# A change to a kernel

A Trainium2 kernel in raw Bass. Each change is traced through the code before it is run; then its result is given, and at the end why.

## The inputs

From the reference program:

~~~python
D_MODEL = 2048
BATCH = 1
SEQ = 256
DEPTH = 2
EPS = 1e-6
POOL_WINDOWS = (2, 4, 8, 16)
POOL_GROUPS = len(POOL_WINDOWS)
POOL_WIDTH = D_MODEL // 2
POOL_GC = POOL_WIDTH // POOL_GROUPS
DSA_HEADS = 16
DSA_HEAD_DIM = 64
DSA_WIDTH = DSA_HEADS * DSA_HEAD_DIM
IDX_HEADS = 16
IDX_DIM = 64
DSA_MAX_TOPK = 256
Q_BLOCK = 128
SWA_Q_HEADS = 32
SWA_KV_HEADS = 4
SWA_HEAD_DIM = 64
SWA_WIDTH = SWA_Q_HEADS * SWA_HEAD_DIM
WINDOW = 128
NUM_BUCKETS = 32
MAX_DISTANCE = 1024
BIAS_HEADS = 32
EVEN_SPLITS = (POOL_WIDTH, POOL_WIDTH,
               DSA_WIDTH, DSA_HEAD_DIM, DSA_HEAD_DIM,
               DSA_WIDTH,
               IDX_HEADS * IDX_DIM, IDX_DIM, IDX_HEADS)
EVEN_IN = sum(EVEN_SPLITS)
EVEN_OUT_IN = POOL_WIDTH + DSA_WIDTH
ODD_SPLITS = (SWA_WIDTH, SWA_KV_HEADS * SWA_HEAD_DIM, SWA_KV_HEADS * SWA_HEAD_DIM, SWA_WIDTH)
ODD_IN = sum(ODD_SPLITS)
DEPTH_2 = 1
N_HEADS = 8
HEAD_DIM = 128
ATTN_W = N_HEADS * HEAD_DIM
MOBA_BLOCK = 256
MOBA_TOPK = 3
LRU_CONV = 4
def setup_inputs(seed=0):
    out = dict(first_inputs(seed))
    for name, value in second_inputs(seed + 1).items():
        if name != "x":
            out[name + "_2"] = value
    return out
def setup_inputs(seed=0):
    import zlib
    import numpy as np
    out = dict(_drawn_inputs(seed))
    spreads = {}
    factors = {'even_norm': 2.721,
     'even_pool_scale': 5.976,
     'even_q_gain': 8.0,
     'even_k_gain': 8.0,
     'odd_norm': 8.0,
     'odd_q_gain': 8.0,
     'odd_k_gain': 8.0,
     'odd_sinks': 8.775,
     'norm_mix_g_2': 12.13,
     'gate_b_2': 30.915,
     'rel_table_2': 200.0,
     'lru_ba_2': 200.0,
     'lru_bx_2': 200.0,
     'norm_mlp_g_2': 110.139,
     'final_g_2': 21.78,
     'lru_conv_b_2': 64.0,
     'lru_lambda_2': 26.472,
     'w_attn_o_2': 7.786,
     'lru_conv_w_2': 8.0,
     'lru_wa_2': 8.0,
     'lru_wx_2': 8.0,
     'w_lru_o_2': 8.0}
    for name, (base, spread) in spreads.items():
        noise = np.random.default_rng([zlib.crc32(name.encode()), seed]).standard_normal(out[name].shape)
        drawn = base * np.exp(spread * noise) if base else spread * noise
        out[name] = jnp.asarray(drawn.astype(out[name].dtype))
    for name, factor in factors.items():
        out[name] = (out[name] * factor).astype(out[name].dtype)
    return out
~~~

## The kernel

This version passes the check below. Parts that the changes do not touch are left out, as marked.

~~~python
import math
from contextlib import ExitStack, contextmanager
import numpy as np
import concourse.bass as bass
from concourse import mybir
F32 = mybir.dt.float32
F32R = mybir.dt.float32r
ALU = mybir.AluOpType
ACT = mybir.ActivationFunctionType
AX_X = mybir.AxisListType.X
P = 128
T = 256
D = 2048
NT = D // P
# ... lines 15 to 18 left out
SUB = 1024
AHEAD = 4
RING = 8
# ... lines 22 to 35 left out
MIX_BLOCKS = L3_BLOCKS + 24
OUT_BLOCKS = MIX_BLOCKS + 8
# ... lines 38 to 46 left out
L2_KEYS, L2_HEADS = 8, (9, 10, 12, 13)
L3_CONV, L3_GATES, L3_LRU, L3_SC = 28, 48, 59, 48
L1_OUT_TILES = (8, 9, 10, 11, 0, 1, 2, 3, 4, 5, 6, 7, 12, 13, 14, 15)
WIDE = 512
# ... lines 51 to 56 stand in the diff
                  ("pool_scale", HALF), ("dsa_q", 1), ("dsa_k", 1), ("swa_q", 1), ("swa_k", 1),
                  ("conv_w", 4 * HALF), ("conv_b", HALF), ("ba", HALF),
                  ("bx", HALF), ("lam", HALF), ("sc_w", 3 * HALF), ("sinks", SWA_HEADS)):
    SMALL[_name] = N_SMALL
    N_SMALL += _n
class Count:
    def __init__(self, sem):
        self.sem, self.base, self.i, self.step = sem, 0, None, 0
    @property
    def value(self):
        return self.base if self.i is None else self.i * self.step + self.base
    def add(self, n=1):
        self.base += n
        return self.value
@contextmanager
def loop(eng, n, steps):
    starts = [c.base for c, _ in steps]
    with eng.Fori(0, n) as i:
        for c, step in steps:
            c.i, c.step = i, step
        yield i
    for (c, step), start in zip(steps, starts):
        assert c.base == start + step, (c.sem, c.base - start, step)
        c.base, c.i = start + n * step, None
class Attention:
    def __init__(self, heads, hd, row0, at):
        self.heads, self.hd, self.row0, self.at = heads, hd, row0, at
# ... lines 84 to 104 left out
    def place(self, u, kt):
        chunk, qt, _ = self.units[u]
# ... lines 107 to 113 left out
    def high_at(self, u):
        last = u == len(self.units) - 1
# ... lines 116 to 124 left out
BEFORE = {}
# ... lines 126 to 131 left out
def build(nc, x_in, w_in, small_in_dram, tables_in, onehot_in, const_in, final_in, gate_in, out):
    n_subs = w_in.shape[0]
    bias_rows = nc.dram_tensor("bias_rows", [DSA_HEADS + SWA_HEADS + MOBA_HEADS, ROWS], F32, kind="Internal")
    place = [-(-nc.sbuf_base // 64) * 64]
    def fixed(name, shape, dt=F32):
        t = nc.alloc_sbuf_tensor_at(name, shape, dt, offset=place[0])
        place[0] += -(-4 * int(np.prod(shape[1:])) // 32) * 32
        assert place[0] <= nc.sbuf_usable_end, (name, place[0])
        return t
    def view(name, shape, offset, dt=F32):
        return nc.alloc_sbuf_tensor_at(name, shape, dt, offset=offset)
# ... lines 143 to 148 stand in the diff
        WL = view("WL", [P, RING, SUB], ring_at, F32R)
        WH = fixed("WH", [P, AHEAD, SUB], F32R)
        h_at = place[0]
        H2 = fixed("H2", [P, NT, 2, T], F32R)
        HH, HL = H2[:, :, 0, :], H2[:, :, 1, :]
        g_at = place[0]
        G2 = fixed("G2", [P, NT, 2, T], F32R)
        GH, GL = G2[:, :, 0, :], G2[:, :, 1, :]
        s_at = place[0]
        S = fixed("S", [P, 8 * HALF, T])
# ... lines 159 to 166 left out
        pts = fixed("pts", [P, 4, 512])
# ... lines 168 to 218 left out
        MIX = view("MIX", [P, 2, D], s_at)
        SG = view("SG", [P, 2, WIDE], s_at + 4 * 16 * T)
        YT = view("YT", [P, 2, WIDE], s_at + 4 * 20 * T)
        GATE_B = [view(f"GATE_B{k}", [P, D], s_at + 4 * t * T) for k, t in enumerate((24, 56, 32))]
# ... lines 223 to 233 stand in the diff
                enumerate(((DSA, unit(6)), (SWA, unit(6)), (MOBA, unit(7))))}
        GP = ctx.enter_context(nc.psum_tensor("GP", [P, 2, 4, T], F32))
        LOG = ctx.enter_context(nc.psum_tensor("LOG", [P, 2, 512], F32))
        PT = ctx.enter_context(nc.psum_tensor("PT", [P, 4, P], F32))
        OP = ctx.enter_context(nc.psum_tensor("OP", [P, 512], F32))
        def gate_sums(gate, n):
# ... lines 240 to 245 stand in the diff
        hi_ready, lo_ready, subs_used = sem("hi_ready"), sem("lo_ready"), sem("subs_used")
        highs_used = sem("highs_used")
        psum_free, lo_taken = sem("psum_free"), sem("lo_taken")
        consts_in = sem("consts_in")
        first_left = sem("first_left")
        gain_in, small_in, sq0_ready = sem("gain_in"), sem("small_in"), sem("sq0_ready")
        x_in_sem = [sem(f"x_in{k}") for k in range(4)]
        hh_ready, hl_ready = sem("hh_ready"), sem("hl_ready")
        gh_ready, gl_ready = sem("gh_ready"), sem("gl_ready")
        sq_ready, ssq_done = sem("sq_ready"), sem("ssq_done")
        var_ready, std_ready = sem("var_ready"), sem("std_ready")
        gate_ready = sem("gate_ready")
        dve_step, pool_step, act_step = sem("dve_step"), sem("pool_step"), sem("act_step")
        consts_set = sem("consts_set")
        rows_done, rows_copied, rows_stored = sem("rows_done"), sem("rows_copied"), sem("rows_stored")
        bias_in = [sem("bias_in0"), sem("bias_in1")]
        idx_ready, idx_free, relu_used = sem("idx_ready"), sem("idx_free"), sem("relu_used")
        score_ready, score_causal = sem("score_ready"), sem("score_causal")
        log_ready, log_free = sem("log_ready"), sem("log_free")
        max_ready, p_ready = sem("max_ready"), sem("p_ready")
        pt_ready, pt_taken, pv_done = sem("pt_ready"), sem("pt_taken"), sem("pv_done")
# ... lines 267 to 273 stand in the diff
        silu1, silu2, kv_head_ready = sem("silu1"), sem("silu2"), sem("kv_head_ready")
        once = {n: sem(n) for n in (
            "va_transposed", "va_taken", "ksq1", "ksq1_summed", "q1_squared", "q1_summed",
# ... lines 277 to 283 left out
        def _(sp):
            for k in range(AHEAD):
                sp.dma_start(X[:, 4 * k:4 * k + 4, :], x_in[:, 4 * k:4 * k + 4, :]).then_inc(x_in_sem[k], 16)
                sp.dma_start(RAW[:, k, :], w_in[k]).then_inc(raw_full[k], 16)
            for k in range(AHEAD, RING):
                sp.dma_start(RAW[:, k, :], w_in[k]).then_inc(raw_full[k], 16)
            with sp.Fori(1, n_subs // RING) as i:
                for k in range(RING):
                    sp.wait_ge(subs_used, RING * i + (k + 1 - RING))
                    sp.dma_start(RAW[:, k, :], w_in[RING * i + k]).then_inc(raw_full[k], 16)
            for h in range(2):
                sp.wait_ge(out_ready, 2 * h + 1)
                sp.dma_start(out[:, h, 0:2 * WIDE], Y[:, h, 0:2 * WIDE]).then_inc(out_done, 16)
                sp.wait_ge(third_ready, h + 1)
                sp.wait_ge(out_ready, 2 * h + 2)
                sp.dma_start(out[:, h, 2 * WIDE:], Y[:, h, 2 * WIDE:]).then_inc(out_done, 16)
            sp.wait_ge(out_done, 16 * 4)
        @block.tensor
        def _(pe):
            sub, blk = Count(subs_used), Count(psum_free)
# ... lines 304 to 313 left out
            def take_sub():
                pe.wait_ge(lo_ready, sub.value + 1)
                return sub.base % AHEAD, sub.base % RING
# ... lines 317 to 323 left out
            def gemm(R2, nkt=NT, k0=0, ready=None, tiles=None, tick=None, after={}, order=range(NT)):
                ps = halves_of(open_block())
                for group in [(j,) for j in range(nkt // 4)] if ready or tiles is not None else [range(nkt // 4)]:
                    for i, j in enumerate(group):
# ... lines 328 to 330 left out
                        pe.wait_ge(hi_ready, sub.value + i + 1)
                        wh = WH[:, (sub.base + i) % AHEAD].rearrange("p (k n) -> p k n", k=4)
                        for k in range(4):
                            if tiles is not None:
                                pe.wait_ge(hl_ready, tiles + 4 * j + k + 1)
# ... lines 336 to 338 left out
                        mm.then_inc(highs_used, 1)
                        if tick and j % 2:
                            tick(j // 2)
                    for j in group:
                        wl = WL[:, take_sub()[1]].rearrange("p (k n) -> p k n", k=4)
                        for k in range(4):
                            for n in range(2):
                                mm = pe.matmul(ps[:, n, 1, :], wl[:, k, n * P:(n + 1) * P],
                                               R2[:, k0 + order[4 * j + k], 0, :], start=False,
                                               stop=(4 * j + k == nkt - 1), skip_group_check=True)
                        mm.then_inc(subs_used, 1)
                        sub.add()
                        if j in after:
# ... lines 352 to 400 stand in the diff
                    if group[0] == 0:
                        places.append(halves_of(open_block()))
                    ps = places[b]
                    for i, j in enumerate(group):
                        if b == 0:
                            pe.wait_ge(gl_ready, waits[j])
                        pe.wait_ge(hi_ready, sub.value + i + 1)
                        wh = WH[:, (sub.base + i) % AHEAD].rearrange("p (k n) -> p k n", k=4)
# ... lines 409 to 412 left out
                        mm.then_inc(highs_used, 1)
                        tick(n)
                        n += 1
                    for j in group:
                        wl = WL[:, take_sub()[1]].rearrange("p (k n) -> p k n", k=4)
# ... lines 418 to 422 left out
                        mm.then_inc(subs_used, 1)
                        sub.add()
            def gemm_pair(R2, tiles, waits, tick):
                halves, n = [], 0
                for b, pairs in ((0, range(6)), (1, range(6)), (0, (6, 7)), (1, (6, 7))):
                    if pairs[0] == 0:
                        halves.append(GP[:, open_block() % 2])
                    for j in pairs:
                        if b == 0 and j % 2 == 0:
                            pe.wait_ge(gl_ready, waits[j // 2])
                        slot, low = take_sub()
                        wh = WH[:, slot].rearrange("p (k n) -> p k n", k=2)
                        wl = WL[:, low].rearrange("p (k n) -> p k n", k=2)
# ... lines 436 to 463 left out
            def attend(a, tick, q_of, k_of, v_of):
                u0, bank0, pk0, f0, _ = BEFORE[a]
                L = LBUF[a]
                for u, d, flush in reversed(a.due(tick)):
                    chunk, qt, _ = a.units[u]
# ... lines 469 to 524 left out
            def index(n):
                if n == 0:
                    pe.wait_ge(psum_free, 5)
                if n >= 2:
                    pe.wait_ge(idx_free, n)
                qt, even = [(qt, heads) for qt in (1, 0) for heads in index_banks(qt)][n]
                nk = P * (qt + 1)
                for m, h0 in enumerate(even):
                    for b in range(2):
                        h, r = h0 + b, slice(HD * b, HD * b + HD)
                        mm = pe.matmul(LOG[:, b, m * nk:(m + 1) * nk],
                                       S[r, h // 2, qt * P:(qt + 1) * P], IKT[r, 0:nk],
                                       start=True, stop=True, skip_group_check=True)
                        if m == len(even) - 1:
                            mm.then_inc(idx_ready, 1)
# ... lines 540 to 635 left out
            def lru_gates(half):
# ... lines 637 to 642 left out
                slot, low = take_sub()
# ... lines 644 to 674 left out
            def turn(n):
                transposes([X[:, 4 * (n // 2) + k, (n % 2) * P:(n % 2 + 1) * P] for k in range(4)],
                           (psum_free, OUT_BLOCKS), xt_ready, (xt_taken, n + 1))
            turn(0)
            for n in range(1, 8):
                gemm(H2)
                turn(n)
# ... lines 682 to 691 stand in the diff
            raw = [Count(raw_full[k]) for k in range(RING)]
            var, used = Count(var_ready), Count(subs_used)
            rounds = [(sub, 16), (blk, 4), (used, 16)] + [(c, 16 * 2) for c in raw]
            def splits(n, tick=None):
                for j in range(n):
                    slot, full = sub.base % AHEAD, sub.base % RING
                    act.wait_ge(raw_full[full], raw[full].add(16))
                    if sub.i is not None or sub.base >= AHEAD:
                        act.wait_ge(highs_used, sub.value - (AHEAD - 1))
                        act.wait_ge(lo_ready, sub.value - (AHEAD - 1))
                    act.activation(WH[:, slot], RAW[:, full], ACT.Copy).then_inc(hi_ready, 1)
                    sub.add()
                    if tick:
                        tick(j)
            def block_splits(tick=None, subs=4):
                if tick:
                    for j in range(2):
                        tick(j)
                        splits(2)
                    for j in range(2, 4):
                        tick(j)
                else:
                    splits(subs)
                leave_low(subs)
            def leave_low(subs):
                act.wait_ge(subs_used, used.add(subs))
                if blk.base:
                    act.wait_ge(psum_free, blk.value)
                blk.add()
                act.activation(LO[:, :, :], halves_of(blk.base - 1)[:, :, 1, :], ACT.Copy).then_inc(lo_taken, 1)
            def wide_splits(n, tick=None):
                splits(n, tick)
                used.add(n)
                blk.add()
            def root(src, dst):
                act.wait_ge(var_ready, var.add())
                act.activation(dst, src, ACT.Sqrt).then_inc(std_ready, 1)
            def token_root():
                root(TF[:, 0:T], TF[:, T:])
            def h_hi(gain, t0, n, ready):
                act.wait_ge(*ready)
                for k in range(n):
                    act.activation(HH[:, bass.ds(t0 + k, 1), :], X[:, bass.ds(t0 + k, 1), :], ACT.Copy,
                                   scale=small[:, bass.ds(t0 + (SMALL[gain] + k), 1)]).then_inc(hh_ready, 1)
# ... lines 736 to 748 left out
            def paired_residual_blocks(gain, tick):
                wide_splits(14, tick)
                first = (psum_free, blk.value)
# ... lines 752 to 976 left out
            def gates():
                act.wait_ge(psum_free, blk.value)
# ... lines 979 to 990 left out
            def hidden_hi(t0):
                act.wait_ge(psum_free, blk.value)
                act.activation(GH[:, bass.ds(t0, 2), :], UT, ACT.Square)
                act.activation(UU, UT, ACT.Square).then_inc(gh_ready, 1)
            def take_turned(n):
                q, h = n // 2, n % 2
# ... lines 997 to 1036 stand in the diff
            hh, gh, gr, steps_n = Count(hh_ready), Count(gh_ready), Count(gate_ready), Count(dve_step)
            std, lo = Count(std_ready), Count(lo_taken)
            adds = [(sub, 16), (used, 16), (blk, 4), (steps_n, 4)]
            rounds = adds + [(lo, 4)]
            def splits(n, tick=None):
                for j in range(n):
                    low = sub.base % RING
                    dve.wait_ge(hi_ready, sub.value + 1)
                    dve.tensor_tensor(WL[:, low], RAW[:, low], WH[:, sub.base % AHEAD].bitcast(F32), ALU.subtract)\
                       .then_inc(lo_ready, 1)
                    sub.add()
                    if tick:
                        tick(j)
            def block_splits(tick):
                tick(0)
                tick(1)
                splits(2)
                tick(2)
                splits(2)
                tick(3)
            def step(ins):
                ins.then_inc(dve_step, 1)
                dve.wait_ge(dve_step, steps_n.add())
            def block_done(n):
                dve.wait_ge(subs_used, used.add(n))
# ... lines 1062 to 1086 left out
            def token_norm(n):
                rsqrt(OP[:, 0:T], D, TF[:, 0:T], TF[:, T:], rs[:, :], (ssq_done, n + 1))
# ... lines 1089 to 1110 left out
            def add_tokens(q, half=None):
                ps = block_done(8).rearrange("p (h n) t -> p h (n t)", h=2)
                for h in range(2):
                    x = XT[:, h, bass.ds(WIDE * q, WIDE)]
                    ins = dve.tensor_tensor(x, ps[:, h], x, ALU.add)
                    if half is not None and h == 0:
                        ins.then_inc(half, 1)
                ins.then_inc(psum_free, 1)
# ... lines 1119 to 1465 left out
            def mix_block(branch, q, tick=None):
# ... lines 1467 to 1476 left out
                for h in range(2):
# ... lines 1478 to 1481 left out
                    if branch:
                        if h:
                            dve.wait_ge(psum_free, blk.value)
# ... lines 1485 to 1495 left out
            for q in range(ROUNDS):
                mix_block(2, q, lambda j: mix_lo(q - 1, j // 2 - 1) if q and j in (3, 5) else None)
            residual_blocks("g_mlp")
            def hidden(t0):
                step(whole(UT))
# ... lines 1501 to 1535 stand in the diff
                rsqrt_of(n[:, 0:1], n[:, 1:2], n[:, 2:3])
                dve.sem_inc(last_rs, 1)
                dve.tensor_scalar(Y[:, h, 0:2 * WIDE], Y[:, h, 0:2 * WIDE], n[:, 2:3], None, ALU.mult)\
# ... lines 1539 to 1558 stand in the diff
            def step(ins):
                ins.then_inc(pool_step, 1)
                pool.wait_ge(pool_step, steps_n.add())
            def squares(n, ready, groups=4):
# ... lines 1563 to 1574 left out
                pool.sem_inc(sq_ready, 1)
# ... lines 1576 to 1616 left out
            pool.sem_inc(once["pooled"], 1)
            load_biases(SWA, (0, 1))
            squares(1, lambda j: (psum_free, L1_BLOCKS - (6, 4, 2, 0)[j]))
            load_biases(SWA, range(2, 8))
            squares(2, lambda j: (psum_free, L2_BLOCKS - (5, 4, 2, 0)[j]))
            load_biases(MOBA, (0, 1))
            for k, done in enumerate(((once["lru_ready"], 1), (once["lru_ready"], 1), (gl_ready, 19))):
# ... lines 1624 to 1630 stand in the diff
    large = 16 + (np.log(np.maximum(n, 1).astype(np.float32) / np.float32(16))
                  / np.float32(math.log(max_distance / 16)) * np.float32(16)).astype(np.int32)
    return np.where(n < 16, n, np.minimum(large, 31))
def shape_constants():
    onehot = np.zeros((33, 3, ROWS), np.float32)
# ... lines 1636 to 1648 left out
def blocks(w, cols, wide=256, tiles=range(NT)):
    w = w[:, cols]
    k, n = w.shape
    w = w.reshape(k // P, P, n)[list(tiles)[:k // P]]
    per = SUB // wide
    w = w.reshape(k // (per * P), per, P, n // wide, wide).transpose(3, 0, 2, 1, 4)
    return w.reshape(-1, P, SUB)
def paired(subs):
    order = [*range(6), *range(8, 14), 6, 7, 14, 15]
# ... lines 1658 to 1663 stand in the diff
    w = f["even_w_in"]
    keys = np.concatenate([w[:, 3072:3200], w[:, 5248:5328], np.zeros((D, 48), np.float32)], axis=1)
    subs = [keys.reshape(4, 4, P, 256).transpose(0, 2, 1, 3).reshape(4, P, SUB)]
    subs += [blocks(w, r(at, 1024)) for at in (4224, 2048, 0, 3200, 1024)]
    pw = f["even_pool_w"].reshape(2, 2, 2, P, 256)
# ... lines 1669 to 1681 left out
    for k, n in enumerate(("w_attn_o_2", "w_lru_o_2", "w_sc_o_2")):
        gates = blocks(w, r(8192 + D * k, D), WIDE).reshape(4, 8, P, SUB)
        outs = blocks(f[n], r(0, D), WIDE).reshape(4, 4, P, SUB)
        subs += [np.concatenate([gates, outs], axis=1).reshape(-1, P, SUB)]
# ... lines 1686 to 1692 stand in the diff
def kernel(**a):
    import concourse.bacc as bacc
    from concourse.bass_utils import run_bass_kernel_spmd
# ... lines 1696 to 1721 left out
~~~

## The check

Each version is built for the chip and then run in the instruction-level simulator with its race detector on. The run must end, and the outputs must be finite and agree with the reference within bounds. A version can fail by a data race, a semaphore race, a deadlock, NaN or inf, wrong values, a read of memory that it has not written, or a refusal by the build. The simulator fills memory that was never written with NaN and refuses most reads of bytes that still belong to an earlier tile. The race detector takes semaphore waits and drains, with what follows from them, as order. Queue order serves between TensorE's matmuls and transposes, except in the row-tile case below; on another engine it does not order a compute instruction's write after an earlier compute instruction's read, whatever the distance. It also counts as data races, when nothing orders them, two engines on one PSUM bank and 32-partition quadrant, reads included; two matmuls from different row tiles of one tiling mode into one bank and quadrant; and two Pool instructions in which different Q7 cores both read or both write the same 16 partitions, the cores being counted from each operand's start partition. A wait on an engine's compute instruction covers its earlier compute instructions. Most reads of SBUF or PSUM bytes last written under another tensor's name are refused, padding included.

## Change 1, to the kernel above

~~~diff
--- before.py
+++ after.py
@@ -51,6 +51,9 @@
 ROUNDS = D // WIDE
 LAST_SUBS = 4
 WARM = 18
+DOWN_ORDER = (0, 1, 2, 3, 6, 4, 5, 7)
+SEVEN = (2, 6)
+SUMS_READ = DOWN_ORDER.index(SEVEN[-1])
 SMALL = {}
 N_SMALL = 0
 for _name, _n in (("g_even", NT), ("g_odd", NT), ("g_mix", NT), ("g_mlp", NT),
@@ -143,6 +146,7 @@
     with ExitStack() as ctx:
         def sem(name):
             return ctx.enter_context(nc.semaphore(name))
+        x_at = place[0]
         X = fixed("X", [P, NT, T])
         ring_at = place[0]
         RAW = fixed("RAW", [P, RING, SUB])
@@ -223,11 +227,17 @@
         UT = S[:, 0:2, :]
         UU = S[:, 4:6, :]
         XT = view("XT", [P, 2, D], s_at + 4 * 32 * T)
-        GAIN = view("GAIN", [P, D], s_at + 4 * 48 * T)
+        GAIN = view("GAIN", [P, D], h_at + 4 * 16 * T)
+        TS = view("TS", [P, 2, 4, WIDE], x_at)
+        TL = view("TL", [P, 2, 4, WIDE], x_at, F32R)
+        TH = view("TH", [P, 2, 4, WIDE], s_at + 4 * 48 * T, F32R)
+        CS = view("CS", [P, 4, P], s_at + 4 * 2 * T)
+        CX = view("CX", [P, 2, 2, 4, P], s_at + 4 * 8 * T, F32R)
+        E1, E2, E3 = pts[:, 0, :], pts[:, 1, :], pts[:, 3, :]
         Y = view("Y", [P, 2, D], s_at + 4 * 16 * T)
         SQ_OUT = view("SQ_OUT", [P, 2 * ROUNDS, WIDE], h_at)
-        PART = view("PART", [P, 2, ROUNDS], s_at + 4 * 12 * T)
-        LAST_RS = view("LAST_RS", [P, 2, 4], s_at + 4 * 13 * T)
+        PART = view("PART", [P, 2, ROUNDS], s_at + 4 * 6 * T)
+        LAST_RS = view("LAST_RS", [P, 2, 4], s_at + 4 * 7 * T)
         LBUF = {a: view(f"L{n}", [P, 2, 4, T], o) for n, (a, o) in
                 enumerate(((DSA, unit(7)), (SWA, unit(5)), (MOBA, gunit(2))))}
         BBUF = {a: view(f"B{n}", [P, 2, 4, T], o) for n, (a, o) in
@@ -240,6 +250,14 @@
             if gate == 0:
                 return LOG[:, n // 2, (n % 2) * T:(n % 2 + 1) * T]
             return OP[:, (n % 2) * T:(n % 2 + 1) * T] if n >= 2 else PT[:, 2 * n:2 * n + 2, :].rearrange("p b q -> p (b q)")
+        def down_banks(half, side):
+            own = [GP[:, (half + k) % 2, 2 * n:2 * n + 2, :].rearrange("p n t -> p (n t)")
+                   for k in range(2) for n in range(2)]
+            rest = [LOG[:, 0, :], LOG[:, 1, :], PT[:, :, :].rearrange("p b q -> p (b q)"), OP[:, :]]
+            return (own, rest) if side else (rest, own)
+        def quarter(side, h, c):
+            at = WIDE * (2 * side + c)
+            return XT[:, h, at:at + WIDE]
         def halves_of(block):
             return GP[:, block % 2].rearrange("p (n h) t -> p n h t", h=2)
         raw_full = [sem(f"raw_full{k}") for k in range(RING)]
@@ -267,7 +285,10 @@
         sums_ready, p_scaled, ot_taken, gated = sem("sums_ready"), sem("p_scaled"), sem("ot_taken"), sem("gated")
         out_ready, out_done, last_squares = sem("out_ready"), sem("out_done"), sem("last_squares")
         xt_ready, xt_taken, gain_last, last_rs = sem("xt_ready"), sem("xt_taken"), sem("gain_last"), sem("last_rs")
-        half_done, half_added, third_ready = sem("half_done"), sem("half_added"), sem("third_ready")
+        third_ready = sem("third_ready")
+        cs_ready, ch_ready, cl_ready = sem("cs_ready"), sem("ch_ready"), sem("cl_ready")
+        ts_ready, th_ready, tl_ready, t_used = sem("ts_ready"), sem("th_ready"), sem("tl_ready"), sem("t_used")
+        e1_ready, acc_taken, k_done, x_done = sem("e1_ready"), sem("acc_taken"), sem("k_done"), sem("x_done")
         mix_ready, mix_turned = sem("mix_ready"), sem("mix_turned")
         gate_b_in = [sem(f"gate_b_in{k}") for k in range(3)]
         q2_squared, q2_summed, q2_taken = sem("q2_squared"), sem("q2_summed"), sem("q2_taken")
@@ -352,49 +373,123 @@
                             after[j]()
                         if tick and j % 2:
                             tick(2 + j // 2)
-            def by_token(R2=G2, n=8, k0=0, first=None, tiles=None, after={}, last=False):
+            def by_token(R2=G2, n=8, k0=0, tiles=None, after={}):
                 ps = GP[:, open_block() % 2].rearrange("p (h n) t -> p h (n t)", h=2)
                 def held(part, h, w, j, k, start=False, stop=False):
                     return pe.matmul(ps[:, h], R2[:, k0 + 2 * j + k, part, h * P:(h + 1) * P], w[:, k],
                                      start=start, stop=stop, skip_group_check=True)
-                def highs(slot, j, h, k):
-                    w = WH[:, slot].rearrange("p (k n) -> p k n", k=2)
-                    held(0, h, w, j, k, start=(j == 0 and k == 0))
-                    return held(1, h, w, j, k)
-                def lows(slot, j, h):
-                    w = WL[:, slot].rearrange("p (k n) -> p k n", k=2)
-                    for k in range(2):
-                        mm = held(0, h, w, j, k, stop=(j == n - 1 and k == 1))
-                    return mm
-                for j in range(n - LAST_SUBS if last else n):
-                    if first is not None:
-                        pe.wait_ge(gl_ready, first + j)
+                for j in range(n):
                     pe.wait_ge(hi_ready, sub.value + 1)
+                    wh = WH[:, sub.base % AHEAD].rearrange("p (k n) -> p k n", k=2)
                     for k in range(2):
                         if tiles is not None:
                             pe.wait_ge(hl_ready, tiles + 2 * j + k + 1)
                         for h in range(2):
-                            mm = highs(sub.base % AHEAD, j, h, k)
+                            held(0, h, wh, j, k, start=(j == 0 and k == 0))
+                            mm = held(1, h, wh, j, k)
                     mm.then_inc(highs_used, 1)
-                    _, low = take_sub()
+                    wl = WL[:, take_sub()[1]].rearrange("p (k n) -> p k n", k=2)
                     for h in range(2):
-                        mm = lows(low, j, h)
+                        for k in range(2):
+                            mm = held(0, h, wl, j, k, stop=(j == n - 1 and k == 1))
                     mm.then_inc(subs_used, 1)
                     sub.add()
                     if j in after:
                         after[j]()
-                if last:
-                    for h in range(2):
-                        for i in range(LAST_SUBS):
-                            j, slot, low = n - LAST_SUBS + i, (sub.base + i) % AHEAD, (sub.base + i) % RING
-                            pe.wait_ge(lo_ready, sub.value + i + 1)
+            def quads(s):
+                hs = [WH[:, (s + i) % AHEAD].rearrange("p (c n) -> p c n", c=2) for i in range(2)]
+                ls = [WL[:, (s + i) % RING].rearrange("p (c n) -> p c n", c=2) for i in range(2)]
+                return ({(0, 0): hs[0][:, 0], (1, 1): hs[0][:, 1], (1, 0): hs[1][:, 0], (0, 1): hs[1][:, 1]},
+                        {(0, 0): ls[0][:, 0], (1, 1): ls[0][:, 1], (1, 0): ls[1][:, 0], (0, 1): ls[1][:, 1]})
+            def add_to(bank, held, w, start=False, stop=False):
+                return pe.matmul(bank, held, w, start=start, stop=stop, skip_group_check=True)
+            def tile(b, k, part, h):
+                return G2[:, 2 * b + k, part, h * P:(h + 1) * P]
+            def eight_products(b, keep, start=False):
+                s = sub.base
+                wh, wl = quads(s)
+                for i, parts in enumerate((((0, 0), (1, 1)), ((1, 0), (0, 1)))):
+                    pe.wait_ge(hi_ready, s + i + 1)
+                    for k, c in parts:
+                        for h in range(2):
+                            add_to(keep[2 * h + c], tile(b, k, 0, h), wh[k, c], start=(start and i == 0))
+                            mm = add_to(keep[2 * h + c], tile(b, k, 1, h), wh[k, c])
+                    mm.then_inc(highs_used, 1)
+                for i, parts in enumerate((((0, 0), (1, 1)), ((1, 0), (0, 1)))):
+                    pe.wait_ge(lo_ready, s + i + 1)
+                    for k, c in parts:
+                        for h in range(2):
+                            mm = add_to(keep[2 * h + c], tile(b, k, 0, h), wl[k, c])
+                    mm.then_inc(subs_used, 1)
+                sub.add(2)
+            def by_output(bs, keep):
+                s, n = sub.base, len(bs)
+                both = [quads(s + 2 * i) for i in range(n)]
+                pe.wait_ge(hi_ready, s + 2 * n)
+                pe.wait_ge(lo_ready, s + 2 * n)
+                for h in range(2):
+                    for c in range(2):
+                        for b, (wh, _) in zip(bs, both):
                             for k in range(2):
-                                highs(slot, j, h, k)
-                            mm = lows(low, j, h)
-                            if h:
-                                mm.then_inc(subs_used, 1)
-                        if h == 0:
-                            mm.then_inc(half_done, 1)
+                                add_to(keep[2 * h + c], tile(b, k, 0, h), wh[k, c])
+                                mm = add_to(keep[2 * h + c], tile(b, k, 1, h), wh[k, c])
+                        if h and c:
+                            mm.then_inc(highs_used, 2 * n)
+                        for b, (_, wl) in zip(bs, both):
+                            for k in range(2):
+                                mm = add_to(keep[2 * h + c], tile(b, k, 0, h), wl[k, c], stop=(b == bs[-1] and k == 1))
+                        mm.then_inc(*((subs_used, 2 * n) if h and c else (k_done, 1)))
+                sub.add(2 * n)
+            def seven_products(g, side, j, keep, acc):
+                s, b, m = sub.base, SEVEN[j], 4 * g + 2 * side + j
+                first = j == 0
+                wh, wl = quads(s)
+                ts, tl = TH[:, m % 2], TL[:, m % 2]
+                pe.wait_ge(hi_ready, s + 2)
+                pe.wait_ge(cl_ready, 2 * g + j + 1)
+                if first:
+                    pe.wait_ge(psum_free, blk.base)
+                plain = ((acc[0], [tile(b, 0, part, 0) for part in range(2)], (0, 0), first),
+                         (keep[1], [CX[:, j, part, 3, :] for part in range(2)], (1, 1), False),
+                         (keep[0], [tile(b, 1, part, 0) for part in range(2)], (1, 0), False))
+                summed = [(bank, [CX[:, j, part, i, :] for part in range(2)], i, first)
+                          for i, bank in enumerate(acc[1:])]
+                summed.append((keep[2], [tile(b, 1, part, 1) for part in range(2)], 3, False))
+                for bank, held, at, start in plain:
+                    add_to(bank, held[0], wh[at], start=start)
+                    mm = add_to(bank, held[1], wh[at])
+                mm.then_inc(highs_used, 2)
+                pe.wait_ge(th_ready, m + 1)
+                for bank, held, i, start in summed:
+                    add_to(bank, held[0], ts[:, i, :], start=start)
+                    add_to(bank, held[1], ts[:, i, :])
+                pe.wait_ge(lo_ready, s + 2)
+                for bank, held, at, _ in plain:
+                    mm = add_to(bank, held[0], wl[at], stop=(not first and bank is acc[0]))
+                mm.then_inc(subs_used, 2)
+                pe.wait_ge(tl_ready, m + 1)
+                for bank, held, i, _ in summed:
+                    mm = add_to(bank, held[0], tl[:, i, :], stop=(not first and i < 3))
+                mm.then_inc(t_used, 1)
+                sub.add(2)
+            def down_pair(g, side):
+                keep, acc = down_banks(blk.base % 2, side)
+                n, ends = 2 * g + side, 2 if g == 3 and side else 1
+                if n:
+                    pe.wait_ge(acc_taken, n)
+                else:
+                    pe.wait_ge(xt_taken, 8)
+                for at, b in enumerate(DOWN_ORDER[:len(DOWN_ORDER) - ends]):
+                    if side == 0:
+                        pe.wait_ge(gl_ready, 28 + 8 * g + b)
+                    if b in SEVEN:
+                        seven_products(g, side, SEVEN.index(b), keep, acc)
+                    else:
+                        eight_products(b, keep, start=(at == 0))
+                if side == 0:
+                    pe.wait_ge(gl_ready, 28 + 8 * g + 7)
+                by_output(DOWN_ORDER[len(DOWN_ORDER) - ends:], keep)
+                blk.add(2)
             def gemm_two(R2, tiles, waits, tick):
                 places, n = [], 0
                 for b, group in ((0, (0, 1)), (1, (0, 1)), (0, (2,)), (1, (2,)), (0, (3,)), (1, (3,))):
@@ -682,10 +777,8 @@
             for g in range(4):
                 if g:
                     gemms(2, H2)
-                by_token(first=28 + 8 * g)
-                by_token()
-                by_token()
-                by_token(last=(g == 3))
+                for side in range(2):
+                    down_pair(g, side)
         @block.scalar
         def _(act):
             sub, blk = Count(hi_ready), Count(psum_free)
@@ -997,40 +1090,63 @@
                 act.wait_ge(xt_ready, n + 1)
                 act.activation(XT[:, h, WIDE * q:WIDE * q + WIDE].rearrange("p (b t) -> p b t", b=4), PT[:, :, :],
                                ACT.Copy).then_inc(xt_taken, 1)
-            def last_square(q, h):
+            def last_square(side, h, c):
+                q = 2 * side + c
+                act.wait_ge(x_done, 4 * side + 2 * h + c + 1)
                 act.activation(SQ_OUT[:, 2 * q + h, :], XT[:, h, WIDE * q:WIDE * q + WIDE], ACT.Square,
                                accum_out=PART[:, h, q:q + 1]).then_inc(last_squares, 1)
+            def sums_hi(g, j):
+                act.wait_ge(cs_ready, 2 * g + j + 1)
+                act.activation(CX[:, j, 0, :, :], CS[:, :, :], ACT.Copy).then_inc(ch_ready, 1)
+            def seven_splits(m):
+                splits(1)
+                slot, full = sub.base % AHEAD, sub.base % RING
+                act.wait_ge(raw_full[full], raw[full].add(16))
+                act.wait_ge(highs_used, sub.value - (AHEAD - 1))
+                act.wait_ge(lo_ready, sub.value - (AHEAD - 1))
+                act.activation(WH[:, slot, 0:WIDE], RAW[:, full, 0:WIDE], ACT.Copy).then_inc(hi_ready, 1)
+                sub.add()
+                act.wait_ge(ts_ready, m + 1)
+                if m >= 2:
+                    act.wait_ge(t_used, m - 1)
+                act.activation(TH[:, m % 2], TS[:, m % 2], ACT.Copy).then_inc(th_ready, 1)
+            def down_pair(g, side):
+                own, rest = down_banks(blk.base % 2, side)
+                for at, b in enumerate(DOWN_ORDER):
+                    if at == SUMS_READ + 2:
+                        act.wait_ge(t_used, 2 * (2 * g + side) + 2)
+                        act.activation(E1, rest[0], ACT.Copy).then_inc(e1_ready, 1)
+                    if b in SEVEN:
+                        seven_splits(4 * g + 2 * side + SEVEN.index(b))
+                    elif at >= 2:
+                        splits(2)
+                used.add(16)
+                blk.add(2)
             for g in range(4):
-                if g == 0:
-                    block_splits()
-                    token_root()
-                    hidden_hi(0)
-                    take_turned(0)
-                    for b in range(1, 8):
-                        block_splits()
-                        hidden_hi(2 * b)
+                for b in range(8):
+                    splits(4)
+                    if b - 1 in SEVEN:
+                        sums_hi(g, SEVEN.index(b - 1))
+                    leave_low(4)
+                    if g == b == 0:
+                        token_root()
+                    hidden_hi(2 * b)
+                    if g == 0:
                         take_turned(b)
-                else:
-                    with loop(act, 2, rounds) as i:
-                        for b in range(4):
-                            block_splits()
-                            hidden_hi(8 * i + 2 * b)
-                if g < 3:
-                    with loop(act, 2, [(sub, 16), (blk, 2), (used, 16)] + [(c, 16 * 2) for c in raw]):
-                        for _ in range(2):
-                            wide_splits(8)
-            for q in range(ROUNDS):
-                splits(min(8, n_subs - sub.base))
-                blk.add()
-                for h in range(2):
-                    act.wait_ge(*((psum_free, blk.value) if h else (half_added, q + 1)))
-                    last_square(q, h)
-                    if q == ROUNDS - 1:
-                        root(LAST_RS[:, h, 0:1], LAST_RS[:, h, 1:2])
-                        act.wait_ge(last_rs, h + 1)
-                        c = slice(2 * WIDE, 3 * WIDE)
-                        act.activation(Y[:, h, c], Y[:, h, c], ACT.Copy, scale=LAST_RS[:, h, 2:3])\
-                           .then_inc(third_ready, 1)
+                for side in range(2):
+                    down_pair(g, side)
+                    if g < 3 or side == 0:
+                        splits(4)
+                    if g == 3:
+                        for h in range(2):
+                            for c in range(2):
+                                last_square(side, h, c)
+                            if side:
+                                root(LAST_RS[:, h, 0:1], LAST_RS[:, h, 1:2])
+                                act.wait_ge(last_rs, h + 1)
+                                c = slice(2 * WIDE, 3 * WIDE)
+                                act.activation(Y[:, h, c], Y[:, h, c], ACT.Copy, scale=LAST_RS[:, h, 2:3])\
+                                   .then_inc(third_ready, 1)
         @block.vector
         def _(dve):
             sub, used, blk = Count(lo_ready), Count(subs_used), Count(psum_free)
@@ -1501,35 +1617,98 @@
                 dve.scalar_tensor_tensor(out=UT, in0=UT, scalar=0.0, in1=rs_of(2), op0=ALU.max, op1=ALU.mult)\
                    .then_inc(psum_free, 1)
                 g_lo(GL[:, bass.ds(t0, 2), :], UU, GH[:, bass.ds(t0, 2), :])
+            def sums_of(j):
+                x = [[UU[:, k, h * P:(h + 1) * P] for h in range(2)] for k in range(2)]
+                s1, n3, n2, m4 = (CS[:, i, :] for i in range(4))
+                dve.tensor_tensor(n3, x[0][1], x[0][0], ALU.subtract)
+                step(dve.tensor_tensor(s1, x[0][1], x[1][1], ALU.subtract))
+                step(dve.tensor_tensor(n2, x[0][0], s1, ALU.subtract))
+                dve.tensor_tensor(m4, x[1][0], n2, ALU.subtract).then_inc(cs_ready, 1)
+            def sums_lo(g, j):
+                dve.wait_ge(ch_ready, 2 * g + j + 1)
+                dve.tensor_tensor(CX[:, j, 1, :, :], CS[:, :, :], CX[:, j, 0, :, :].bitcast(F32), ALU.subtract)\
+                   .then_inc(cl_ready, 1)
+            def weight_sums(m):
+                a, b = sub.base % RING, (sub.base + 1) % RING
+                for i in range(2):
+                    dve.wait_ge(raw_full[(a, b)[i]], 16 * ((sub.base + i) // RING + 1))
+                if m >= 2:
+                    dve.wait_ge(t_used, m - 1)
+                ts = TS[:, m % 2]
+                step(dve.tensor_tensor(ts[:, 0:2, :], RAW[:, a].rearrange("p (c n) -> p c n", c=2),
+                                       RAW[:, b:b + 1, WIDE:].to_broadcast([P, 2, WIDE]), ALU.add))
+                step(dve.tensor_tensor(ts[:, 2, :], ts[:, 0, :], RAW[:, a, WIDE:], ALU.add))
+                dve.tensor_tensor(ts[:, 3, :], ts[:, 2, :], RAW[:, b, 0:WIDE], ALU.add).then_inc(ts_ready, 1)
+            def seven_splits(m):
+                splits(1)
+                low, slot = sub.base % RING, sub.base % AHEAD
+                dve.wait_ge(hi_ready, sub.value + 1)
+                dve.tensor_tensor(WL[:, low, 0:WIDE], RAW[:, low, 0:WIDE], WH[:, slot, 0:WIDE].bitcast(F32),
+                                  ALU.subtract).then_inc(lo_ready, 1)
+                sub.add()
+                dve.wait_ge(th_ready, m + 1)
+                dve.tensor_tensor(TL[:, m % 2], TS[:, m % 2], TH[:, m % 2].bitcast(F32), ALU.subtract)\
+                   .then_inc(tl_ready, 1)
+            def take_sums(n, acc):
+                x = [[quarter(n % 2, h, c) for c in range(2)] for h in range(2)]
+                dve.wait_ge(t_used, 2 * n + 2)
+                dve.tensor_tensor(x[0][1], acc[1], x[0][1], ALU.add)
+                dve.tensor_tensor(x[1][1], acc[1], x[1][1], ALU.add)
+                dve.wait_ge(e1_ready, n + 1)
+                step(dve.tensor_tensor(E2, acc[3], E1, ALU.subtract))
+                step(dve.tensor_tensor(E3, acc[2], E2, ALU.add))
+                dve.sem_inc(acc_taken, 1)
+                dve.tensor_tensor(x[0][0], x[0][0], E1, ALU.add)
+                dve.tensor_tensor(x[0][1], x[0][1], E2, ALU.add)
+                dve.tensor_tensor(x[1][0], x[1][0], E3, ALU.subtract)
+                step(dve.tensor_tensor(x[1][1], x[1][1], E3, ALU.add))
+            def take_output(n, keep, h, c):
+                if h and c:
+                    dve.wait_ge(subs_used, used.value)
+                else:
+                    dve.wait_ge(k_done, 3 * n + 2 * h + c + 1)
+                x = quarter(n % 2, h, c)
+                return dve.tensor_tensor(x, keep[2 * h + c], x, ALU.add)
+            def down_pair(g, side):
+                n = 2 * g + side
+                keep, acc = down_banks(blk.base % 2, side)
+                for at, b in enumerate(DOWN_ORDER):
+                    if at == SUMS_READ + 2:
+                        take_sums(n, acc)
+                    if b in SEVEN:
+                        m = 2 * n + SEVEN.index(b)
+                        weight_sums(m)
+                        seven_splits(m)
+                    elif at >= 2:
+                        splits(2)
+                used.add(16)
+                blk.add(2)
+                if g < 3 or side == 0:
+                    splits(4)
+                return keep
             for g in range(4):
-                if g == 0:
+                for b in range(8):
                     splits(4)
-                    token_norm(3)
-                    hidden(0)
-                    for b in range(1, 8):
-                        splits(4)
-                        hidden(2 * b)
-                else:
-                    with loop(dve, 2, rounds + [(gh, 4)]) as i:
-                        for b in range(4):
-                            splits(4)
-                            hidden(8 * i + 2 * b)
+                    if b - 1 in SEVEN:
+                        sums_lo(g, SEVEN.index(b - 1))
+                    if g == b == 0:
+                        token_norm(3)
+                    hidden(2 * b)
+                    if b in SEVEN:
+                        sums_of(SEVEN.index(b))
                 if g == 0:
                     dve.wait_ge(xt_taken, 2 * ROUNDS)
                 if g < 3:
-                    with loop(dve, 2, [(sub, 16), (used, 16), (blk, 2)]) as i:
-                        for b in range(2):
-                            splits(8)
-                            add_tokens(2 * i + b)
-            def last_gain(q):
-                c = slice(WIDE * q, WIDE * q + WIDE)
-                return dve.tensor_tensor(Y[:, :, c], XT[:, :, c], GAIN[:, None, c].to_broadcast([P, 2, WIDE]), ALU.mult)
-            dve.wait_ge(gain_last, 16)
+                    for side in range(2):
+                        keep = down_pair(g, side)
+                        for h in range(2):
+                            take_output(2 * g + side, keep, h, 0)
+                            take_output(2 * g + side, keep, h, 1).then_inc(psum_free, 1)
+            def gain(h, c):
+                c = slice(WIDE * c, WIDE * c + WIDE)
+                return dve.tensor_tensor(Y[:, h, c], XT[:, h, c], GAIN[:, c], ALU.mult)
             def last_norm(h):
-                c = slice(3 * WIDE, 4 * WIDE)
-                dve.wait_ge(*((psum_free, blk.value + 1) if h else (half_added, ROUNDS)))
-                step(dve.tensor_tensor(Y[:, h, c], XT[:, h, c], GAIN[:, c], ALU.mult))
-                dve.wait_ge(last_squares, 2 * ROUNDS - 1 + h)
+                dve.wait_ge(last_squares, 6 + 2 * h)
                 n = LAST_RS[:, h]
                 step(dve.tensor_reduce(n[:, 3:4], PART[:, h, :], AX_X, ALU.add))
                 dve.tensor_scalar(n[:, 0:1], n[:, 3:4], 1.0 / D, EPS, ALU.mult, ALU.add).then_inc(var_ready, 1)
@@ -1539,20 +1718,18 @@
                    .then_inc(out_ready, 1)
                 c = slice(3 * WIDE, 4 * WIDE)
                 dve.tensor_scalar(Y[:, h, c], Y[:, h, c], n[:, 2:3], None, ALU.mult).then_inc(out_ready, 1)
-            for q in range(ROUNDS - 1):
-                splits(min(8, n_subs - sub.base))
-                add_tokens(q, half_added)
-                if q:
-                    last_gain(q - 1)
-            splits(n_subs - sub.base)
-            dve.wait_ge(psum_free, blk.value)
-            step(last_gain(ROUNDS - 2))
-            for h in range(2):
-                dve.wait_ge(*((subs_used, used.value + 8) if h else (half_done, 1)))
-                x = XT[:, h, 3 * WIDE:]
-                dve.tensor_tensor(x, GP[:, blk.base % 2, 2 * h:2 * h + 2, :].rearrange("p n t -> p (n t)"), x, ALU.add)\
-                   .then_inc(psum_free if h else half_added, 1)
-                last_norm(h)
+            dve.wait_ge(gain_last, 16)
+            for side in range(2):
+                keep = down_pair(3, side)
+                for h in range(2):
+                    for c in range(2):
+                        take_output(6 + side, keep, h, c).then_inc(x_done, 1)
+                        dve.wait_ge(x_done, 4 * side + 2 * h + c + 1)
+                        if c and side == 0:
+                            dve.sem_inc(psum_free, 1)
+                        step(gain(h, 2 * side + c))
+                    if side:
+                        last_norm(h)
         @block.gpsimd
         def _(pool):
             steps_n = Count(pool_step)
@@ -1624,7 +1801,7 @@
                 pool.wait_ge(*done)
                 pool.dma_start(GATE_B[k][:, :], gate_in[k:k + 1, :].to_broadcast([P, D])).then_inc(gate_b_in[k], 16)
             squares(3, lambda j: (psum_free, MIX_BLOCKS + 2 + 2 * j))
-            pool.wait_ge(psum_free, OUT_BLOCKS)
+            pool.wait_ge(psum_free, OUT_BLOCKS + 3 * 12 + 8)
             pool.dma_start(GAIN[:, :], final_in.to_broadcast([P, D])).then_inc(gain_last, 16)
 def buckets(max_distance):
     n = np.arange(T)
@@ -1658,6 +1835,11 @@
     return subs[order]
 def two_first(subs):
     return subs[[0, 1, 4, 5, 2, 6, 3, 7, *range(8, 16)]]
+def quarters(w):
+    w = w.reshape(8, 2, P, 2, 2, WIDE)
+    subs = np.stack([np.concatenate([w[:, 0, :, :, 0], w[:, 1, :, :, 1]], axis=-1),
+                     np.concatenate([w[:, 1, :, :, 0], w[:, 0, :, :, 1]], axis=-1)])
+    return subs.transpose(3, 1, 0, 2, 4)[:, list(DOWN_ORDER)].reshape(-1, P, SUB)
 def weight_stream(a):
     f = {n: np.asarray(v, np.float32)[0] for n, v in a.items() if np.ndim(v) > 2}
     r = lambda at, n: slice(at, at + n)
@@ -1686,7 +1868,7 @@
     subs += [blocks(f["w_out_2"], r(0, D))]
     up = blocks(f["w_mlp_up_2"], r(0, 4 * D)).reshape(4, 32, P, SUB)
     for g in range(4):
-        subs += [up[g], blocks(f["w_mlp_down_2"][D * g:D * g + D], r(0, D), WIDE)]
+        subs += [up[g], quarters(f["w_mlp_down_2"][D * g:D * g + D])]
     return np.concatenate(subs, axis=0)
 def tiles(v):
     return np.asarray(v, np.float32).reshape(-1, P).T
~~~

### Trace

1. Hunks in order.
- Constants: `DOWN_ORDER = (0,1,2,3,6,4,5,7)`, `SEVEN = (2,6)`, so `SUMS_READ = 4`.
- `x_at` names the base of X.
- Views: GAIN moves into H2. TS/TL lie over X, TH at S tiles 48-63, CS at 2-3, CX at 8-15, E1-E3 in pts. PART moves to tile 6, LAST_RS to 7.
- `down_banks` and `quarter` choose PSUM banks and XT columns.
- Semaphores: half_done and half_added go; cs, ch, cl, ts, th, tl, t_used, e1, acc_taken, k_done and x_done come.
- TensorE: `by_token` loses `first` and `last`; `down_pair` with eight-product, seven-product and by-output forms replaces it in the MLP.
- ScalarE and VectorE: loops unrolled, sums, partial splits, new tail.
- Pool: GAIN waits for `OUT_BLOCKS + 3 * 12 + 8`.
- Host: `quarters` packs the down weights.

2. Algebra. Write A[h][k] for activations and W[k][c] for weights. `sums_of` gives s1=A10-A11, n3=A10-A00, n2=A00-s1, m4=A01-n2. `weight_sums` takes a=[W00|W11], b=[W10|W01], so the sums are W00+W01, W11+W01, W00+W01+W11 and all four. acc0=A00·W00 and E2=acc3-acc0. C01 = m4·W11 + acc1 + E2: the W11 coefficient is A01, W01 gives A00, W00 gives 0. E3=acc2+E2 has W00: A11-A10, W01: A11, W11: A11. C10 = A11·(all)-E3 gives W00: A10, W10: A11, the rest 0. C11 = acc1+E3 gives W01: A10, W11: A11, W00: 0. C00 is acc0+A01·W10. All four are right, and `take_sums` has these signs.

3. Packing. `w.reshape(8, 2, P, 2, 2, WIDE)` has axes b,k,P,side,c,n. The stack and `transpose(3, 1, 0, 2, 4)` give side,b,sub,P,1024, then DOWN_ORDER. This matches `quads` and `quarter`.

4. PSUM start flags. At at=0, `start and i == 0` touches (0,0) for banks 0 and 2 and (1,1) for banks 1 and 3, once each, on the first of two matmuls. acc0..3 start at j=0 only. Stops come at j=1 for acc and in `by_output` for keep. No second group shares a bank: GP gives 4 banks, LOG 2, PT 1, OP 1.

5. Bank handover. Side 0 keeps in LOG/PT/OP and accumulates in GP; side 1 the reverse. At n=0 the wait is `xt_taken, 8` (PT evacuated), and gl_ready 28 follows token_norm's read of OP. Acc banks wait for `psum_free, blk.base`. At n=1 keep=GP waits for `acc_taken, 1`, raised after the waited E3 step, and e1_ready was waited on before; that covers acc0 to acc3. Side 1's acc waits for psum_free after side 0's two increments, covering four outputs. Does the next up block start too early? `open_block`'s body is left out. The pair raises psum_free after h=0, which empties GP[half], and again after h=1, the same two-block rotation as before.

6. Bank collisions. ScalarE reads acc[0] while VectorE reads acc[1], different banks; both follow `t_used, 2n+2`, the last acc write. In `by_output`, k_done 3n+1, +2, +3 release banks 0, 1, 2 while TensorE is on later banks. Bank 3 waits for the full subs_used.

7. Split lead. Four subs must be split before at=0. The old tail `splits(n_subs - sub.base)` with fewer than eight fits a lead of four. New totals: 32 up, 12+4 per side, and no trailing 4 on the last side, so the end is exactly n_subs. Last trip, `by_output((5,7))`: hi_ready s+4 is awaited; ScalarE's sub s+3 needs highs_used s, which at=5 supplies. No cycle. The trailing `splits(4)` of other pairs needs highs from `by_output`, which waits for no output read.

8. Seven-split waits. Is the unsplit half of sub b read? `plain` uses (0,0), (1,1), (1,0) only; W01 enters through RAW. VectorE waits for `16 * ((sub.base + i) // RING + 1)`, e.g. absolute sub 12 gives 32 on slot 4, the second fill. A refill waits for subs_used, which needs lo_ready, issued after those RAW reads. ScalarE's E1 copy precedes its at=6 splits and waits for t_used of at=4, whose subs both engines have already split. That closes the deadlock question.

9. TS, TL and TH reuse. m=2 waits for t_used 1, the end of product 0, in slot 0. Middle m=9 waits for 8, which is m=7 done, the same slot 1. TL over TS: the write follows th_ready (ScalarE's read), elementwise in place on identical addresses; fp32 `tensor_tensor` stays in 1x per the Trainium skill's perf-mode table, so no half-split hazard. TS is fully rewritten under its own name before it is read again. X's last readers: transposes (xt_taken 8), squares (ssq_done through token_norm). Closed.

10. CS/CX. m4's cs_ready covers the rest of CS; s1 and n2 are stepped. CS is rewritten at b=6 after ch_ready at b=3. CX of the next group is written at b=3, after `leave_low` has waited for later TensorE work. UU is overwritten by ScalarE only after the next hidden's psum_free increment, issued after `sums_of` on VectorE. cl_ready 2g+j+1 comes from b=3 and b=7, before down needs it.

11. Same-engine VectorE hazards. x[0][1] and x[1][1] are updated from acc1, then two steps intervene before reuse. The last step covers x[0][0]. E2 and E3 are stepped. E1's next write follows th/t_used of the next pair, which depend on VectorE instructions after its reads. The final `gain` follows an x_done wait. Every tensor_tensor has at most one PSUM input.

12. Overlaps. CX takes tiles 8-15, Y 16-31, XT 32-47, TH 48-63; PART and LAST_RS lie clear of UU at 4-5. SQ_OUT takes H2 tiles 0-15, GAIN 16-23. GAIN's DMA waits for 36+8 blocks beyond OUT_BLOCKS, exactly group 3's last hidden, after which H2 is unread. Homes of LO, TF and rs are left out, so a clash with CS, CX or pts cannot be excluded.

13. Tail. last_squares: 4 from side 0, then 6 and 8, matching `6 + 2 * h`. PART has q 0..3 for each h by then. ScalarE's root and third-quarter scale follow var_ready and last_rs; the gains were stepped. out_ready rises twice per h, as SP expects. psum_free rises twice on side 0, which side 1's seven product needs.

14. Increments above one. `mm.then_inc(highs_used, 2)` and `subs_used, 2 * n` are compute increments of 2 or 4. The Trainium skill's overview says compute semaphores step by 1. No printed line shows a builder check on it, and the counts agree with the waits, so this stays a small build risk.

15. Weighing. No printed line yields a race, cycle or wrong value. The riskiest new access is the reuse of GP as keep on side 1, closed by `pe.wait_ge(acc_taken, n)` after the E3 step. Remaining risk lies in the unseen homes of LO, TF and rs and in the larger increments. The version is forecast to pass.

Verdict before the run: it passes the check (chance of passing: 77 in 100).

### Result

The version passed the check.

## Why change 1 passed

A near version failed with a data race:

~~~text
PsumBankConflict: PSUM bank conflict (core 0): Activation READ(GP) and the earlier DVE READ(GP) both use PSUM bank 2, partitions 0-31, and nothing orders them: the earlier instruction is DVE instruction #1461 and engine Activation is only synchronized with DVE instructions through #1458.
Prior Instruction I-20260 : DVE TensorTensor wait:S[t_used]>=2 out=[dt.float32@XT_109_set:[[4096, 128], [1, 512]]] in=[dt.float32@GP_set+1024:[[2048, 128], [1, 512]], dt.float32@XT_109_set:[[4096, 128], [1, 512]]] op=AluOpType.add 
[cut]
~~~

From that version to this one:

~~~diff
--- before.py
+++ after.py
@@ -1653,5 +1653,4 @@
                 x = [[quarter(n % 2, h, c) for c in range(2)] for h in range(2)]
                 dve.wait_ge(t_used, 2 * n + 2)
-                dve.tensor_tensor(x[0][0], acc[0], x[0][0], ALU.add)
                 dve.tensor_tensor(x[0][1], acc[1], x[0][1], ALU.add)
                 dve.tensor_tensor(x[1][1], acc[1], x[1][1], ALU.add)
@@ -1660,4 +1659,5 @@
                 step(dve.tensor_tensor(E3, acc[2], E2, ALU.add))
                 dve.sem_inc(acc_taken, 1)
+                dve.tensor_tensor(x[0][0], x[0][0], E1, ALU.add)
                 dve.tensor_tensor(x[0][1], x[0][1], E2, ALU.add)
                 dve.tensor_tensor(x[1][0], x[1][0], E3, ALU.subtract)
~~~

The easiest break is the read of the extra accumulators. In ScalarE's `down_pair`, `act.activation(E1, rest[0], ACT.Copy)` waits for `t_used`, and on side 0 `rest` holds the GP banks. VectorE's `take_sums` starts on the same semaphore, `dve.wait_ge(t_used, 2 * n + 2)`. That wait orders both engines after TensorE, but not against each other.

In the near version VectorE's first instruction after the wait was `dve.tensor_tensor(x[0][0], acc[0], x[0][0], ALU.add)`. The message prints `wait:S[t_used]>=2` and `GP_set+1024`, which fits `acc[0]` at n=0, in bank 2; ScalarE's READ(GP) of that bank is then likely the E1 copy. The check counts two engines on one bank and quadrant, reads included, so this is a race.

In this version only ScalarE reads `acc[0]`. VectorE takes that value from SBUF with `dve.tensor_tensor(x[0][0], x[0][0], E1, ALU.add)`, after `dve.wait_ge(e1_ready, n + 1)`. Its two reads before that wait are of `acc[1]`, another bank.

The rule comes from the stated check and the message. The Trainium skill's PSUM page agrees: simultaneous ScalarE and VectorE reads of one bank and quadrant raised `PSUM_COLLISION` on trn2. The near version on a chip: not run.

The trace in hindsight. The forecast was right. Step 6 decided it: ScalarE reads `acc[0]` while VectorE reads `acc[1]`, both after `t_used`. Step 15 ranked the `acc_taken` handover as riskiest instead, though step 6 had closed the place where the near version broke. 

The pass settles, for the build and simulator, step 14's increments of 2 and 4 and step 12's doubt about LO, TF and rs, which rested on left-out lines. Step 5's block rotation leaned on the unprinted `open_block` and step 10's `psum_free` order on `hidden`; the run raised no fault there. It settles nothing about the chip.

To carry over. When ScalarE and VectorE both start on accumulator banks after one TensorE semaphore, list the bank each reads before the next wait between them, because that shared wait does not order two reads of one bank and quadrant.
